# Hybrid sequence model: attention, recurrent, cross-attention, MLP, and two mixed-branch layers

A Trainium2 kernel in Tile, and a series of changes to it. Each change is traced through the code, then its result is given.

Weights stream through DMA in blocks, and each is split into a high and a low part, so that `mm3` forms a near-fp32 product from three matmuls in PSUM. Projection generators such as `lin` and `lin_t` yield between groups of matmuls, and `drive` advances the active generators, among them `attention` and `cross`, once at every such yield of a projection that it runs. Except for a last pair under `fine`, the results of a `lin` pair are not used at once: `lin` puts the consumer in `self.pend` and a later `flush` calls it, while `defer` and `tick` postpone norm statistics and rope work by a counted number of ticks. SBUF tiles share slots by tag, 16 for `g4` and 10 for `h2`. Semaphores are generated from the order in which the code traces the accesses to a tile, so a read is protected only by writes traced before it.

## The inputs

The reference program's inputs, by name, type and shape:

~~~text
x: float32 [1, 256, 1024]
mem: float32 [1, 256, 1024]
positions: int32 [1, 256]
norm_mix_g: float32 [1, 1024]
w_in: float32 [1, 1024, 2560]
conv_w: float32 [1, 4, 512]
conv_b: float32 [1, 512]
rg_a_w: float32 [1, 2, 8, 64, 64]
rg_a_b: float32 [1, 2, 8, 64]
rg_x_w: float32 [1, 2, 8, 64, 64]
rg_x_b: float32 [1, 2, 8, 64]
rg_lambda: float32 [1, 2, 512]
w_out: float32 [1, 1024, 1024]
norm_cross_g: float32 [1, 1024]
norm_mem_g: float32 [1, 1024]
w_cq: float32 [1, 1024, 512]
w_ck: float32 [1, 1024, 512]
w_cv: float32 [1, 1024, 512]
w_co: float32 [1, 512, 1024]
norm_mlp_g: float32 [1, 1024]
w_mlp_in: float32 [1, 1024, 4096]
w_mlp_out: float32 [1, 4096, 1024]
norm_final_g: float32 [1024]
ln_mix_2: float32 [2, 1024]
w_in_2: float32 [2, 1024, 6944]
mla_g_qa_2: float32 [2, 384]
mla_w_uq_2: float32 [2, 384, 384]
mla_g_kva_2: float32 [2, 128]
mla_w_ukv_2: float32 [2, 128, 512]
mla_g_qn_2: float32 [2, 96]
mla_g_kn_2: float32 [2, 96]
diff_g_qn_2: float32 [2, 32]
diff_g_kn_2: float32 [2, 32]
diff_lq1_2: float32 [2, 32]
diff_lk1_2: float32 [2, 32]
diff_lq2_2: float32 [2, 32]
diff_lk2_2: float32 [2, 32]
diff_g_sub_2: float32 [2, 64]
hgrn_lb_logits_2: float32 [2, 2, 256]
hgrn_g_on_2: float32 [2, 64]
w_branch_2: float32 [2, 4, 256, 1024]
w_out_2: float32 [2, 1024, 1024]
ln_ffn_2: float32 [2, 1024]
w_gate_up_2: float32 [2, 1024, 5632]
w_down_2: float32 [2, 2816, 1024]
~~~

## The kernel

This version passes the check below. Parts that the changes do not touch are left out, as marked.

~~~python
import math
from contextlib import ExitStack
import numpy as np
import concourse.bass as bass
import concourse.tile as tile
from concourse import mybir
F32 = mybir.dt.float32
F32R = mybir.dt.float32r
BF16 = mybir.dt.bfloat16
I32 = mybir.dt.int32
U8 = mybir.dt.uint8
AF = mybir.ActivationFunctionType
OP = mybir.AluOpType
AX = mybir.AxisListType.X
PSUM = bass.MemoryType.PSUM
T = 256
D = 1024
KD = D // 128
EPS = 1e-6
FF2 = 2816
TB = 8
LAYERS = 2
BRANCHES = (1, 0, 2, 3)
OUT_ORDER = (4, 5, 6, 7, 0, 1, 2, 3)
NL, NX = 3, 4
NW = 5
SB = 8
WARM = 36
G4, H2 = 16, 10
A0, A1 = 2, 4
X0, X1 = 1, 5
D0, D1 = 2, 4
M0, M1 = 1, 2
HA, HR, HM, HN = 200, 100, 100, 400
OFF = {}
_o = 0
for _n, _w in (("c_q", 384), ("c_kv", 128), ("k_rope", 32), ("fnet", 256), ("dq", 256), ("dk", 256),
               ("dv", 256), ("hq", 256), ("hi", 256), ("hff", 256), ("hfb", 256), ("hg", 256),
               ("gate", 4096)):
    OFF[_n] = (_o, _w)
    _o += _w
def _cols(name):
    o, w = OFF[name]
    return np.arange(o, o + w)
def _forget_cols():
    f, b = _cols("hff").reshape(4, 64), _cols("hfb").reshape(4, 64)
    return np.stack([f, b], 1).reshape(-1)
def _krope_cols():
    o, _ = OFF["k_rope"]
    t1, t2 = np.arange(o, o + 16), np.arange(o + 16, o + 32)
    return np.concatenate([t2, t1, t2, t1, t1, t2, t1, t2])
def plan():
    p = []
    r = np.arange
    def f(key, idx, cols, order=None):
        p.append((key, idx, cols, "F" if order is None else order))
    def t(key, idx, cols):
        p.append((key, idx, cols, "T"))
    t("w_in", (0,), 1536 + r(512))
    f("w_in", (0,), r(512))
    f("w_in", (0,), 512 + r(512))
    t("w_in", (0,), 1024 + r(512))
    f("w_in", (0,), 2048 + r(512))
    f("w_ck", (0,), r(512))
    f("w_out", (0,), r(1024), OUT_ORDER)
    f("w_cq", (0,), r(512))
    t("w_cv", (0,), r(512))
    f("w_co", (0,), r(1024))
    f("w_mlp_in", (0,), r(4096))
    f("w_mlp_out", (0,), r(1024))
    for l in range(LAYERS):
        f("w_in_2", (l,), _forget_cols())
        t("w_in_2", (l,), _cols("fnet"))
        for n in ("hq", "hg", "dq", "dk", "c_kv"):
            f("w_in_2", (l,), _cols(n))
        f("w_in_2", (l,), _krope_cols())
        f("w_in_2", (l,), _cols("c_q"))
        t("w_in_2", (l,), np.concatenate([_cols("hi"), _cols("dv")]))
        for n in BRANCHES:
            w = 1024 if n != BRANCHES[-1] else 256
            for o in range(0, 1024, w):
                f("w_in_2", (l,), _cols("gate")[n * 1024 + o:n * 1024 + o + w])
                f("w_branch_2", (l, n), o + r(w))
        f("w_out_2", (l,), r(1024))
        f("w_gate_up_2", (l,), np.concatenate(
            [np.concatenate([j * 128 + r(128), FF2 + j * 128 + r(128)]) for j in range(FF2 // 128)]))
        f("w_down_2", (l,), r(1024))
    return p
def stream_array(inp):
    tiles = []
    for key, idx, cols, kind in plan():
        w = np.asarray(inp[key])[idx][:, cols]
        k, n = w.shape
        w = w.reshape(k // 128, 128, n)
        if not isinstance(kind, str):
            w, kind = w[list(kind)], "F"
        if kind == "F":
            w = w.reshape(k // 128, 128, n // 128, 128).transpose(2, 0, 1, 3).reshape(-1, 128, 128)
        else:
            w = w.reshape(k // 128, 128, n // 128, 128).transpose(0, 2, 1, 3).reshape(-1, 128, 128)
        tiles.append(w)
    a = np.concatenate(tiles, axis=0)
    assert a.shape[0] % TB == 0, a.shape
    return np.ascontiguousarray(a.reshape(-1, TB, 128, 128).transpose(0, 2, 1, 3)).reshape(-1, 128, TB * 128)
class Cols:
    def __init__(self):
        self.at, self.parts, self.n = {}, [], 0
    def add(self, name, a):
        a = np.ascontiguousarray(a, dtype=np.float32).reshape(128, -1)
        self.at[name] = (self.n, a.shape[1])
        self.parts.append(a)
        self.n += a.shape[1]
    def array(self):
        return np.concatenate(self.parts, axis=1)
def fm(v):
    v = np.asarray(v)
    return np.moveaxis(v.reshape((v.shape[0] // 128, 128) + v.shape[1:]), 0, 1)
def rep(v, n):
    return np.tile(np.asarray(v), n)
def mla_rows(odd):
    plain = np.arange(64)
    a, b = 64 + np.arange(16), 80 + np.arange(16)
    return np.concatenate([a, b, b, a, plain] if odd else [plain, a, b, b, a])
def params(inp):
# ... lines 125 to 129 left out
    c.add("invf", np.tile((f32(10000.0) ** (-np.arange(32, dtype=f32) / f32(32))).astype(f32), 4))
# ... lines 131 to 154 left out
def small_weights(inp, l):
    uq = np.asarray(inp["mla_w_uq_2"][l])
    cols = np.concatenate([h * 96 + mla_rows(h % 2) for h in range(4)])
    uq = uq[:, cols].reshape(3, 128, 512).transpose(1, 0, 2).reshape(128, 1536)
    ukv = np.asarray(inp["mla_w_ukv_2"][l])
    kn = np.concatenate([h * 128 + np.arange(64) for h in range(4)])
    return np.concatenate([uq, ukv[:, kn], ukv[:, kn + 64]], axis=1)
def gate_blocks(inp):
    a = [np.asarray(inp[n])[0].reshape(2, 4, 2, 64, 64) for n in ("rg_a_w", "rg_x_w")]
    a = np.stack(a, 0)
    return np.ascontiguousarray(a.transpose(3, 4, 0, 1, 2, 5)).reshape(2, 64, 16, 64)
def constants():
# ... lines 167 to 169 left out
    c.add("sgn", np.tile(np.repeat([-1.0, 1.0], 32), 2))
    c.add("ssum", np.tile(np.eye(64), (2, 2)))
# ... lines 172 to 210 left out
def masks():
    s = np.arange(128)
    m = np.zeros((128, 7, 128))
    for li in range(7):
        b = 1 << li
        m[:, li] = (s[:, None] // (2 * b) == s[None] // (2 * b)) & (s[:, None] // b != s[None] // b)
    return m.reshape(128, 7 * 128).astype(np.uint8)
def bc(ap, shape):
    return ap.to_broadcast(shape)
class Kern:
    def __init__(self, ctx, tc, a, pcols, ccols, depth=5, ahead=2):
# ... lines 222 to 225 left out
        pool = lambda n, b, **k: ctx.enter_context(tc.tile_pool(name=n, bufs=b, **k))
# ... lines 227 to 248 left out
    def g4(self, name, dt=F32, shape=None):
        return self.gp.tile(shape or [128, 4, T], dt, name=name, tag="g4", bufs=G4)
    def small(self, name, n, dt=F32):
        return self.sp.tile([128, 16], dt, name=name, tag="small", bufs=24)[:, :n]
    def ps(self, name):
        return self.px.tile([128, 512], F32, name=name, tag="px")
    def pso(self, name):
        return self.po.tile([128, 512], F32, name=name, tag="po")
    def psl(self, name):
        return self.pl.tile([128, 512], F32, name=name, tag="pl")
    def C(self, name):
        o, n = self.cc.at[name]
        return self.ct[:, o:o + n]
    def G(self, name):
        o, n = self.pc.at[name]
        return self.pt[:, o:o + n]
    def _dma(self):
        if self.nd >= self.nblk:
            return
        w = self.wp.tile([128, TB * 128], F32, name="w", tag="w", bufs=NW)
# ... lines 269 to 278 left out
    def _split(self):
# ... lines 280 to 286 left out
        hi = self.wp.tile([128, SB * 128], F32R, name="whi", tag="whi", bufs=4)[:, :size * 128]
        lo = self.wp.tile([128, SB * 128], F32R, name="wlo", tag="wlo", bufs=4)[:, :size * 128]
# ... lines 289 to 304 left out
    def segment(self, key, idx, ncols, kind):
        assert self.plan[self.seg] == (key, idx, ncols, kind), (self.plan[self.seg], key, idx, ncols, kind)
        self.seg += 1
    def mm3(self, out, wh, wl, xh, xl, first, last, shared=False):
        mm = self.nc.tensor.matmul
        mm(out, wh, xh, start=first, stop=False, skip_group_check=shared)
        mm(out, wh, xl, start=False, stop=False, skip_group_check=shared)
        mm(out, wl, xh, start=False, stop=last, skip_group_check=shared)
    def split(self, hi, lo, src, scale=1.0):
        nc = self.nc
        nc.scalar.activation(hi, src, AF.Copy, scale=scale)
        if isinstance(scale, float) and scale == 1.0:
            nc.vector.tensor_tensor(lo, src, hi.bitcast(F32), op=OP.subtract)
        else:
            nc.vector.scalar_tensor_tensor(lo, src, scale, hi.bitcast(F32), op0=OP.mult, op1=OP.subtract)
    def rpow(self, name, src, n, mul, add):
        v = self.small("v", n)
        self.nc.vector.tensor_scalar(v, src, mul, add, op0=OP.mult, op1=OP.add)
        r = self.small(name, n)
        self.last_pow = self.nc.gpsimd.tensor_tensor(r, v, self.mhalf[:, :n], op=OP.pow)
        return r
    def bcast(self, r, cols, name):
        out = self.ps(name).rearrange("p (c t) -> p c t", t=T)
        for i, s in enumerate(cols):
            for h in range(2):
# ... lines 330 to 333 left out
                else:
                    src = self.sp.tile([128, n, 128 // n], F32, name="rep", tag="rep", bufs=4)
# ... lines 336 to 340 left out
    def token_sums(self, ps, squares):
        for h in range(2):
            for i, (s, e) in enumerate(squares):
                self.nc.tensor.matmul(ps[:, h], s[:, h * 128:h * 128 + 128], e,
                                      start=(i == 0), stop=(i == len(squares) - 1))
class Norm:
    def __init__(self, K, n=KD, eng=None):
        self.K, self.n, self.k, self.filled = K, n, 0, 0
        self.eng = eng or K.nc.vector
        self.acc = None
    def square(self, src, scale=None):
        K = self.K
# ... lines 353 to 362 left out
        self.filled += n
        if self.filled % 2 == 0:
            sq = self.sq
            K.defer(lambda: self.add(sq))
    def add(self, sq):
        K = self.K
        self.k += 2
        if self.acc is None:
            self.acc = sq
        else:
            self.eng.tensor_tensor(self.acc, self.acc, sq, op=OP.add)
        if self.k == self.n:
            a = self.acc
            self.eng.tensor_tensor(a[:, 0], a[:, 0], a[:, 1], op=OP.add)
    def sums(self):
        K = self.K
        assert self.k == self.n
        st = K.ps("ss")[:, :2]
        K.token_sums(st.rearrange("p (h n) -> p h n", h=2), [(self.acc[:, 0], K.C("ones")[:, :1])])
        return st
    def spread(self, r, name):
        K = self.K
        p = K.bcast(r.rearrange("p (h n) -> p h n", h=2), [slice(0, 1)], name + "p")
        b = K.sp.tile([128, T], F32, name=name + "b", tag="rb", bufs=3)
        K.nc.scalar.activation(b, p[:, 0, :], AF.Copy)
        return b
def run(gen):
    for _ in gen:
        pass
def interleave(filler, gens):
    gens = list(gens)
    fill = iter(filler)
    more = True
    while more or gens:
        if more:
            more = next(fill, StopIteration) is not StopIteration
        gens = [g for g in gens if next(g, StopIteration) is not StopIteration]
def advance(gens):
    return [g for g in gens if next(g, StopIteration) is not StopIteration]
def urgent(tc, gen, offset):
    while True:
        with tc.high_priority(offset):
            if next(gen, StopIteration) is StopIteration:
                return
        yield
class Body(Kern):
    def h2(self, name, dt=F32):
        return self.gp.tile([128, 2, T], dt, name=name, tag="h2", bufs=H2)
    def own(self, name, shape=None):
        return self.gp.tile(shape or [128, 2, T], F32, name=name, tag=name, bufs=1)
    def defer(self, f, n=1):
        while len(self.deferred) <= n:
            self.deferred.append([])
        self.deferred[n].append(f)
    def tick(self):
        if self.deferred:
            for f in self.deferred.pop(0):
                f()
    def boundary(self):
        self.tick()
        self.flush()
    def flush(self):
        p, self.pend = self.pend, []
        for f, a in p:
            f(*a)
    def lin(self, key, idx, M, act, consume, K=KD, fine=False, half=False, m0=0):
        self.segment(key, idx, M * 128, "F")
        for m in range(0, M, 2):
            n = min(2, M - m)
            ps = self.psl("pl").rearrange("p (c t) -> p c t", c=2)
            one = fine and m + 2 >= M
            for c in range(n):
                for k in range(K):
                    wh, wl = self.wtile()
                    xh, xl = act(k)
                    self.mm3(ps[:, c, :], wh, wl, xh, xl, k == 0, k == K - 1)
                self.tick()
                if c == n - 1 or one or half:
                    self.flush()
                if one:
                    consume(m0 + m + c, ps[:, c:c + 1], 1)
                if half and c < n - 1:
                    yield
            if n == 1:
                self.tick()
            if not one:
                self.pend.append((consume, (m0 + m, ps[:, :n], n)))
            yield
    def lin_w(self, key, idx, M, act, consume, K=KD, fine=False):
        self.segment(key, idx, M * 128, "F")
        mm = self.nc.tensor.matmul
        for m in range(0, M, 2):
            ps = self.pw.tile([128, 2, 2, T], F32, name="pw", tag="pw")
            one = fine and m + 2 >= M
            for c in range(2):
                for k in range(K):
                    wh, wl = self.wtile()
                    x = act(k)
                    mm(ps[:, c], wh, x, start=k == 0, stop=False, skip_group_check=True)
                    mm(ps[:, c, 0], wl, x[:, 0], start=False, stop=k == K - 1, skip_group_check=True)
                self.tick()
                if c == 1 or one:
                    self.flush()
                if one:
                    consume(m + c, ps[:, c:c + 1], 1)
            if not one:
                self.pend.append((consume, (m, ps, 2)))
            yield
    def joined(self, ps, n, name):
        t = self.h2(name)[:, :n]
        self.nc.scalar.activation(t, ps[:, :, 1], AF.Copy)
        self.nc.vector.tensor_tensor(t, ps[:, :, 0], t, op=OP.add)
        return t
    def lin_k(self, key, idx, M, act, consume, K=KD):
        self.segment(key, idx, M * 128, "T")
        ps = [self.ps("plk").rearrange("p (c t) -> p c t", c=2) for _ in range(M // 2)]
        for k in range(K):
            wh, wl = self.wtile(M)
            xh, xl = act(k)
            for c in range(M):
                s = slice(c * 128, c * 128 + 128)
                self.mm3(ps[c // 2][:, c % 2], wh[:, s], wl[:, s], xh, xl, k == 0 and c % 2 == 0, k == K - 1, True)
            if k >= K - 2:
                self.tick()
        for c in range(0, M, 2):
            self.pend.append((consume, (c, ps[c // 2], 2)))
        yield
    def lin_t(self, key, idx, ncols, act, consume, K=KD, steps=2):
        self.segment(key, idx, ncols, "T")
        ps = [self.psl("pl") for _ in range(2)]
        mm = self.nc.tensor.matmul
        for k in range(K):
            wh, wl = self.wtile(ncols // 128)
            xh, xl = act(k)
            for h in range(2):
                o = ps[h][:, :ncols]
                s = slice(h * 128, h * 128 + 128)
                mm(o, xh[:, s], wh, start=(k == 0), stop=False)
                mm(o, xh[:, s], wl, start=False, stop=False)
                mm(o, xl[:, s], wh, start=False, stop=(k == K - 1))
            if k % 2:
                self.boundary()
                if k < K - 1 and (k + 1) % (K // steps) == 0:
                    yield
        for h in range(2):
            consume(h, ps[h][:, :ncols])
        yield
    def drive(self, items):
        active = []
        for it in items:
            what, g = it if isinstance(it, tuple) else ("run", it)
            if what in ("start", "begin"):
                if what == "start":
                    self.flush()
                active.append(g)
            elif what == "need":
                self.flush()
                run(g)
            else:
                for _ in (g() if what == "lin" else g):
                    active = advance(active)
    def softmax(self, ps, scale, bias=None, normalize=True):
# ... lines 525 to 551 left out
    def times(self, p, r):
        for q in range(2):
            self.nc.scalar.activation(p[:, q], p[:, q], AF.Copy, scale=r[:, q:q + 1])
# ... lines 555 to 563 left out
    def swap(self, src, n):
        s = self.h2("sw")
        for b in range(0, 128, n):
            o = b ^ n
            self.nc.sync.dma_start(s[o:o + n], src[b:b + n])
        return s
    def square(self, src, name="sq"):
        s = self.h2(name)
        self.nc.scalar.activation(s, src, AF.Square)
        return s
    def setup(self):
        nc, a, cst = self.nc, self.a, self.cst
        self.h = cst.tile([128, KD, T], F32, name="h")
        self.misc = cst.tile([128, 512], F32, name="misc")
        self.pt = cst.tile([128, a["P"].shape[1]], F32, name="pt")
        self.ct = cst.tile([128, a["C"].shape[1]], F32, name="ct")
        self.xx = cst.tile([128, KD, 2, T], F32R, name="xx")
        self.xh, self.xl = self.xx[:, :, 0], self.xx[:, :, 1]
        z = cst.tile([128, 128], BF16, name="warm")
# ... lines 583 to 598 left out
    def setup_late(self):
        nc, a, cst = self.nc, self.a, self.cst
        self.gb = [self.g4(f"gb{i}", shape=[128, 8, 128]) for i in range(2)]
        for i in range(2):
            nc.gpsimd.memset(self.gb[i], 0.0)
            for s in range(2):
                nc.sync.dma_start(self.gb[i][64 * s:64 * s + 64, :, 64 * s:64 * s + 64],
                                    a["gw"][s, :, 8 * i:8 * i + 8])
    def load_mem(self):
        self.mem = [self.g4(f"mem{i}") for i in range(2)]
        for i in range(2):
            self.nc.sync.dma_start(self.mem[i], self.a["memT"][:, 4 * i:4 * i + 4])
    def derived(self):
# ... lines 612 to 616 left out
        nc.vector.tensor_tensor(ab, t, lam, op=OP.max)
        one = self.misc[:, 16:24]
        nc.gpsimd.memset(one, math.e)
        nab = self.small("l2", 8)
        nc.vector.tensor_scalar(nab, ab, -1.0, None, op0=OP.mult)
        u = self.small("l3", 8)
        nc.gpsimd.tensor_tensor(u, one, nab, op=OP.pow)
        d = self.small("l4", 8)
        nc.vector.tensor_scalar(d, u, 2.0, None, op0=OP.add)
# ... lines 626 to 652 left out
    def rope_tables(self):
# ... lines 654 to 657 left out
        def new():
            n[0] += 1
            return buf[(n[0] - 1) // 16][:, (n[0] - 1) % 16]
        def ts(x, s1, s2, o0, o1):
            y = new()
            g.tensor_scalar(y, x, s1, s2, op0=o0, op1=o1)
            return y
        def tt(x, y, op):
            z = new()
            g.tensor_tensor(z, x, y, op=op)
            return z
        MAGIC = 12582912.0
        def rnd(x, s):
            return ts(ts(x, s, MAGIC, OP.mult, OP.add), -MAGIC, 1.0, OP.add, OP.mult)
        def mul(x, s):
            return ts(x, s, 0.0, OP.mult, OP.add)
        C = (6.283203125, -1.7818063497543335e-05, 2.430837753308879e-10)
# ... lines 675 to 684 left out
        def turns(k, parts):
            w = mul(k, parts[0])
            w = tt(w, rnd(w, 1.0), OP.subtract)
            w = tt(w, mul(k, parts[1]), OP.add)
            return tt(w, mul(k, parts[2]), OP.add)
# ... lines 690 to 707 left out
        self.rope = cst.tile([128, 2, T], F32, name="rope")
    def rope_spread(self):
# ... lines 710 to 713 left out
        sel = self.gp.tile([128, 4, 128], F32, name="sel", tag="h2", bufs=H2)
# ... lines 715 to 723 left out
    def prep(self, src, k0, norm, g, xh, xl, n):
        for k in range(k0, k0 + n):
            self.split(xh[:, k], xl[:, k], src[:, k], scale=g[:, k:k + 1])
        norm.square(src[:, k0:k0 + n])
    def act(self, xh, xl):
        return lambda k: (xh[:, k], xl[:, k])
    def norm_later(self, norm, name, at=2, width=D):
        out = {}
        def first():
            out["r"] = self.rpow(name + "r", norm.sums(), 2, 1.0 / width, EPS)
        def second():
            out["b"] = norm.spread(out["r"], name)
        def ahead(f):
            with self.tc.high_priority(HN):
                f()
        self.defer(lambda: ahead(first), at)
        self.defer(lambda: ahead(second), at + 1)
        return out
    def bT(self, b, c=2):
        return b.rearrange("p (o t) -> p o t", o=1).to_broadcast([128, c, T])
    def block1(self):
        nc = self.nc
        V = nc.vector
# ... lines 747 to 749 left out
        for j in range(8):
            self.prep(h, j, n1, self.G("norm_mix_g"), self.xh, self.xl, 1)
        r1 = self.norm_later(n1, "n1", 1)
        self.derived()
        tables = self.rope_tables()
# ... lines 755 to 779 left out
        def c_u(k, ps, n):
            V.tensor_tensor(ut[:, k:k + n], ps, self.bT(r1["b"], n), op=OP.mult)
# ... lines 782 to 789 left out
            def f(k, ps, n):
                qe = self.h2("qe")
                V.tensor_tensor(qe, ps, self.bT(r1["b"]), op=OP.mult)
                sw = self.swap(qe, 32)
                def later():
                    V.tensor_tensor(qe, qe, self.bT(self.rope[:, 0]), op=OP.mult)
                    V.tensor_tensor(sw, sw, self.bT(self.rope[:, 1]), op=OP.mult)
                    V.tensor_tensor(dst[:, k:k + 2], qe, sw, op=OP.add)
                self.defer(later)
# ... lines 799 to 859 left out
        def late():
            self.load_mem()
            for _ in range(3):
                yield
            self.rope_spread()
            yield
        yt = self.g4("yt")
        def c_y(k, ps, n):
            y = yt[:, k:k + 2]
            V.tensor_tensor(y, ps, self.bT(r1["b"]), op=OP.mult)
            w = self.h2("yw")
            nc.scalar.activation(w, y, AF.Square, scale=math.sqrt(0.044715))
            V.scalar_tensor_tensor(w, w, 1.0, y, op0=OP.add, op1=OP.mult)
            nc.scalar.activation(w, w, AF.Tanh, scale=math.sqrt(2 / math.pi))
            V.scalar_tensor_tensor(y, w, 1.0, y, op0=OP.add, op1=OP.mult)
        vv = self.g4("vv", shape=[128, 2, 512])
        def c_v(half, ps):
            nc.scalar.activation(vv[:, half], ps, AF.Copy, scale=r1["r"][:, half:half + 1])
        mix_h = [self.g4(f"mxh{i}", F32R) for i in range(2)]
        mix_l = [self.g4(f"mxl{i}", F32R) for i in range(2)]
        lnc = self.h2("lnc")
        o, n = self.cc2.at["lnc"]
        nc.sync.dma_start(lnc.rearrange("p q t -> p (q t)"), self.a["C2"][:, o:o + n])
        def attention():
            yield
            live = {}
            po = None
            for s in range(8 + A1):
                if s < 8:
                    c, r0 = divmod(s, 2)
                    r = slice(64 * r0, 64 * r0 + 64)
                    ps = self.ps("sc").rearrange("p (q t) -> p q t", q=2)
                    for q in range(2):
                        nc.tensor.matmul(ps[:, q], qr[r, c, q * 128:q * 128 + 128], kr[r, c], start=True, stop=True)
                    live[s] = self.softmax(ps, 0.125, lnc)[0]
                if 0 <= s - A0 < 8:
                    live[s - A0] = self.transpose_p(live[s - A0])
                if 0 <= s - A1:
                    hd = s - A1
                    if hd % 4 == 0:
                        po = self.pso("po").rearrange("p (c t) -> p c t", c=2)
                    pt = live.pop(hd)
                    o = po[64 * (hd % 2):64 * (hd % 2) + 64, (hd // 2) % 2]
                    for k in range(2):
                        nc.tensor.matmul(o, vv[:, k, hd * 64:hd * 64 + 64], pt[:, k], start=(k == 0), stop=(k == 1))
                    if hd % 4 == 3:
                        i = 2 * (hd // 4)
                        self.split(mix_h[0][:, i:i + 2], mix_l[0][:, i:i + 2], po)
                yield
        def rec():
            for i in (0, 2):
                y = yt[:, i:i + 2]
                V.tensor_tensor(y, y, self.hh[:, i:i + 2], op=OP.mult)
                self.split(mix_h[1][:, i:i + 2], mix_l[1][:, i:i + 2], y, scale=0.5)
            yield
        ck = self.g4("ck")
        cv = self.g4("cv", shape=[128, 2, 512])
        mact = lambda k: (mh[k // 4][:, k % 4], ml[k // 4][:, k % 4])
        def c_ck(k, ps, n):
            V.tensor_tensor(ck[:, k:k + 2], ps, self.bT(rm["b"]), op=OP.mult)
        def c_cv(half, ps):
            nc.scalar.activation(cv[:, half], ps, AF.Copy, scale=rm["r"][:, half:half + 1])
        lw = lambda c: self.lin("w_in", (0,), 4, x, c, half=True)
        mp = mem_prep()
        at = urgent(self.tc, attention(), HA)
        self.drive([("begin", late()), ("begin", rg), lw(c_rope(qr)), ("begin", mp), lw(c_rope(kr)),
                    ("start", at), self.lin_t("w_in", (0,), 512, x, c_v, steps=4), lw(c_y),
                    self.lin("w_ck", (0,), 4, mact, c_ck, half=True), ("need", rg), ("need", rec()), ("need", at)])
        self.flush()
        n2 = Norm(self)
        xact = self.act(self.xh, self.xl)
        def residual(norm, g, scale=None, also=None):
            def f(k, ps, n):
                hs = h[:, k:k + n]
                if scale is None:
                    V.tensor_tensor(hs, ps, hs, op=OP.add)
                else:
                    t = self.joined(ps, n, "rs")
                    V.tensor_tensor(t, t, self.bT(scale["b"], n), op=OP.mult)
                    V.tensor_tensor(hs, hs, t, op=OP.add)
                self.prep(h, k, norm, g, self.xh, self.xl, n)
                if also:
                    also[0].square(hs, also[1][:, k:k + n])
            return f
        self.residual = residual
        xmix = lambda k: (mix_h[OUT_ORDER[k] // 4][:, k % 4], mix_l[OUT_ORDER[k] // 4][:, k % 4])
        run(self.lin("w_out", (0,), 8, xmix,
                     residual(n2, self.G("norm_cross_g")), fine=True))
        self.flush()
        r2 = self.norm_later(n2, "n2", 1)
        cq = self.g4("cq")
        def c_cq(k, ps, n):
            V.tensor_tensor(cq[:, k:k + n], ps, self.bT(r2["b"], n), op=OP.mult)
        ch, cl = self.g4("ch", F32R), self.g4("cl", F32R)
        def cross():
            yield
            yield
            live = {}
            po = None
            for s in range(4 + X1):
                if s < 4:
                    ps = self.ps("sc").rearrange("p (q t) -> p q t", q=2)
                    for q in range(2):
                        nc.tensor.matmul(ps[:, q], cq[:, s, q * 128:q * 128 + 128], ck[:, s], start=True, stop=True)
                    live[s] = self.softmax(ps, float(128 ** -0.5))[0]
                if 0 <= s - X0 < 4:
                    live[s - X0] = self.transpose_p(live[s - X0])
                if 0 <= s - X1:
                    hd = s - X1
                    if hd % 2 == 0:
                        po = self.pso("po").rearrange("p (c t) -> p c t", c=2)
                    pt = live.pop(hd)
                    for k in range(2):
                        nc.tensor.matmul(po[:, hd % 2], cv[:, k, hd * 128:hd * 128 + 128], pt[:, k],
                                         start=(k == 0), stop=(k == 1))
                    if hd % 2:
                        self.split(ch[:, hd - 1:hd + 1], cl[:, hd - 1:hd + 1], po)
                yield
        at = urgent(self.tc, cross(), HA)
        self.drive([("begin", at), self.lin("w_cq", (0,), 4, xact, c_cq, half=True),
                    self.lin_t("w_cv", (0,), 512, mact, c_cv, steps=4), ("need", at)])
        n3 = Norm(self)
        run(self.lin("w_co", (0,), 8, self.act(ch, cl), residual(n3, self.G("norm_mlp_g")), K=4, fine=True))
        self.flush()
        r3 = self.norm_later(n3, "n3")
        hid = [self.g4(f"hd{i}", F32R, [128, 2, 2, T]) for i in range(16)]
        def c_mlp(k, ps, n):
            t = self.joined(ps, n, "rl")
            t2 = self.h2("rl2")
            V.scalar_tensor_tensor(t2, t, 0.0, t, op0=OP.max, op1=OP.mult)
            self.split(hid[k // 2][:, :, 0], hid[k // 2][:, :, 1], t2)
        run(self.lin_w("w_mlp_in", (0,), 32, lambda k: self.xx[:, k], c_mlp))
        self.flush()
        b3 = r3["b"]
        V.tensor_tensor(b3, b3, b3, op=OP.mult)
        n4, n5 = Norm(self), Norm(self)
        gg = self.misc[:, 240:248]
        V.tensor_tensor(gg, self.G("norm_final_g"), self.G("ln_mix0"), op=OP.mult)
        run(self.lin_w("w_mlp_out", (0,), 8, lambda k: hid[k // 2][:, k % 2],
                     residual(n4, gg, scale=r3, also=(n5, self.G("norm_final_g"))), K=32, fine=True))
        self.flush()
        return n4, n5
    def between(self, n4, n5):
        V, h = self.nc.vector, self.h
        out = {}
        def first():
            r4 = self.rpow("n4r", n4.sums(), 2, 1.0 / D, EPS)
            s = self.small("n5s", 2)
            V.tensor_tensor(s, n5.sums(), r4, op=OP.mult)
            V.tensor_tensor(s, s, r4, op=OP.mult)
            r5 = self.rpow("n5r", s, 2, 1.0 / D, EPS)
            out["r4"] = r4
            out["r"] = self.small("n45", 2)
            V.tensor_tensor(out["r"], r5, r4, op=OP.mult)
        def second():
            out["b"] = n4.spread(out["r"], "n45")
            out["b4"] = n4.spread(out["r4"], "n4")
        def third():
            for k in range(KD):
                V.scalar_tensor_tensor(h[:, k], h[:, k], self.G("norm_final_g")[:, k:k + 1], out["b4"],
                                       op0=OP.mult, op1=OP.mult)
                if k % 2:
                    yield
        self.defer(first, 2)
        self.defer(second, 3)
        self.closing = third()
        return out
    def hgrn_bounds(self):
        V = self.nc.vector
        lb = self.G("lb").rearrange("p (l n) -> p l n", l=2)
        d = self.small("lbd", 4)
        V.tensor_tensor(d, lb[:, 1], lb[:, 0], op=OP.subtract)
        t = self.small("lbt", 4)
        self.nc.scalar.activation(t, d, AF.Tanh, scale=0.5)
        self.cA = self.misc[:, 200:208].rearrange("p (a b) -> p a b", a=2)
        self.cB = self.misc[:, 208:216].rearrange("p (a b) -> p a b", a=2)
        V.memset(self.cA[:, 0], 0.5)
        V.memset(self.cB[:, 0], 0.5)
        V.tensor_scalar(self.cB[:, 1], t, -0.25, 0.25, op0=OP.mult, op1=OP.add)
        V.tensor_scalar(self.cA[:, 1], t, 0.25, 0.75, op0=OP.mult, op1=OP.add)
        self.cN = self.misc[:, 216:224].rearrange("p (a b) -> p a b", a=2)
        V.tensor_scalar(self.cN, self.cB, -1.0, None, op0=OP.mult)
    def diff_lambdas(self):
        nc, V = self.nc, self.nc.vector
        lq = self.h2("lq")
        lq = lq.rearrange("p c t -> p (c t)")[:, :256]
        a = self.a["lq"]
        nc.sync.dma_start(lq, bass.AP(tensor=a.tensor, offset=a.offset, ap=[[0, 128], [1, 256]]))
        q = lq.rearrange("p (l n i d) -> p l n i d", l=2, n=2, i=2)
        pr = self.h2("lqp").rearrange("p c t -> p (c t)")[:, :128].rearrange("p (l n d) -> p l n d", l=2, n=2)
        for l in range(2):
            V.tensor_tensor(pr[:, l], q[:, l, :, 0], q[:, l, :, 1], op=OP.mult)
        sm = self.small("lqs", 4)
        V.tensor_reduce(sm, pr.rearrange("p l n d -> p (l n) d"), AX, OP.add)
        e = self.small("lqe", 4)
        ec = self.misc[:, 224:228]
        nc.gpsimd.memset(ec, math.e)
# ... lines 1057 to 1062 left out
    def layer(self, l, rx, nxt):
        nc = self.nc
        V = nc.vector
# ... lines 1066 to 1074 left out
        tabs, dt = self.g4("tabs"), self.g4("dt")
        o, _ = self.cc2.at["qtab"]
        nc.sync.dma_start(tabs[:, :3].rearrange("p c t -> p (c t)"), self.a["C2"][:, o:o + 3 * T])
        o, _ = self.cc2.at["dcos"]
        nc.sync.dma_start(dt[:, 0:3:2], bass.AP(tensor=self.a["C2"].tensor, offset=self.a["C2"].offset + o,
                                                ap=[[self.a["C2"].shape[1], 128], [0, 2], [1, T]]))
# ... lines 1081 to 1094 left out
        def out_split(n, src):
            i, o = divmod(2 * n, 4)
            self.split(oh[i][:, o:o + 2], ol[i][:, o:o + 2], src)
        def scaled(dst):
            def f(k, ps, n):
                V.tensor_tensor(dst[:, k:k + n], ps, self.bT(rx["b"], n), op=OP.mult)
            return f
# ... lines 1102 to 1107 left out
        vh = self.g4("vh", shape=[128, 2, 512])
        at = [self.g4(f"at{i}", shape=[128, 8, 128]) for i in range(2)]
        tots = [self.sp.tile([128, 512 >> i], F32, name=f"tot{i}", tag=f"tot{i}", bufs=1) for i in range(2)]
        def c_forget(k, ps, n):
# ... lines 1112 to 1119 left out
        def c_hq(j, ps, n):
            for par in range(2):
                r, o = slice(64 * par, 64 * par + 64), slice(64 - 64 * par, 128 - 64 * par)
                V.tensor_tensor(q0[r, par::2], ps[r], rx["b"][r].rearrange("p (o t) -> p o t", o=1)
                                .to_broadcast([64, 2, T]), op=OP.mult)
                nc.scalar.activation(q0[o, par::2], q0[r, par::2], AF.Copy)
        def c_hg(j, ps, n):
            V.tensor_tensor(hgt, ps, self.bT(rx["b"]), op=OP.mult)
            nc.scalar.activation(hgt, hgt, AF.Tanh, scale=0.5)
        def hgrn():
            ad, ao = at
            V.tensor_tensor(hq, q0, fz, op=OP.mult)
            yield
# ... lines 1133 to 1144 left out
            mk = self.sp.tile([128, 1024], U8, name="mk", tag="rb", bufs=3)[:, :896]
            nc.sync.dma_start(mk, self.a["M"])
            for li in range(7):
                B = 1 << li
                nb = 512 // B
                qz = self.gp.tile([128, 4, T], F32, name="qz", tag="qz", bufs=2)
                nc.gpsimd.memset(qz, 0.0)
                for z in range(2):
                    half = lambda a: a[rows[z]].rearrange("p h (n s b) -> p (h n) s b", s=2, b=B)[:, :, 1 - z]
                    nc.scalar.activation(half(qz), half(hq), AF.Copy)
                for hp in range(2):
                    ps = self.ps("ph").rearrange("p (k t) -> p k t", k=4)
# ... lines 1157 to 1163 left out
                    def view(a, o, *dims):
                        a = a[rows[z]]
                        return bass.AP(tensor=a.tensor, offset=a.offset + o, ap=[list(a.ap[0]), *dims])
# ... lines 1167 to 1213 left out
            def stack(dst, src, order):
                parts = [self.h2("dhi", F32R), self.h2("dlo", F32R)]
                self.split(*parts, src)
                for r0 in range(4):
                    for i, p in enumerate(order):
                        nc.sync.dma_start(dst[r0 // 2][32 * i:32 * i + 32, r0 % 2::2].bitcast(F32),
                                          parts[p][32 * r0:32 * r0 + 32].bitcast(F32))
# ... lines 1221 to 1260 left out
        def c_kv(j, ps, n):
            V.tensor_tensor(ckv, ps[:, 0], rx["b"], op=OP.mult)
        def c_kr(j, ps, n):
            V.tensor_tensor(kro, ps[:, 0], rx["b"], op=OP.mult)
# ... lines 1265 to 1360 left out
        fx = self.own("fx")
        def c_vh(half, ps):
            nc.scalar.activation(vh[:, half], ps, AF.Copy, scale=rx["r"][:, half:half + 1])
        def c_fx(half, ps):
            nc.scalar.activation(fx[:, half], ps, AF.Copy, scale=rx["r"][:, half:half + 1])
        def fnet():
            dft = self.own("dft")
            o, _ = self.cc2.at["dft"]
            nc.sync.dma_start(dft.rearrange("p s n -> p (s n)"), self.a["C2"][:, o:o + 2 * T])
            pf = self.ps("pf").rearrange("p (c t) -> p c t", c=2)
# ... lines 1371 to 1389 left out
        L = (l,)
# ... lines 1391 to 1393 left out
        def c_gate(n, m):
            if m == 0:
                gates[n] = [self.g4(f"gt{i}") for i in range(2)]
            def f(k, ps, c):
                t = self.h2("gz")
                V.tensor_tensor(t, ps, self.bT(rx["b"]), op=OP.mult)
                i, o = divmod(k, 4)
                nc.scalar.activation(gates[n][i][:, o:o + 2], t, AF.Tanh, scale=0.5)
            return f
# ... lines 1403 to 1418 left out
        mixers = {n: urgent(self.tc, m, HM) for n, m in ((3, hgrn()), (2, diff()), (0, mla()), (1, fnet()))}
        items = [self.lin(k2, L, 4, x, c_forget), self.lin_t(k2, L, 256, x, c_fx), ("start", mixers[1]), self.lin(k2, L, 2, x, c_hq), ("start", mixers[3]),
                 self.lin(k2, L, 2, x, c_hg), self.lin(k2, L, 2, x, scaled(dqe)), self.lin(k2, L, 2, x, scaled(dke)),
                 ("start", mixers[2]),
                 self.lin(k2, L, 1, x, c_kv), self.lin(k2, L, 1, x, c_kr), self.lin(k2, L, 3, x, scaled(cq)),
                 ("start", mixers[0]),
                 self.lin_t(k2, L, 512, x, c_vh)]
        for n in BRANCHES:
            if n == BRANCHES[2] and self.closing:
                items.append(("begin", self.closing))
                self.closing = None
            M = 8 if n != BRANCHES[-1] else 2
            for m in range(0, 8, M):
                items.append(("lin", lambda n=n, m=m, M=M: self.lin(k2, L, M, x, c_gate(n, m), m0=m)))
                items.append(("need", mixers[n]))
                items.append(("lin", lambda n=n, m=m, M=M: self.lin(
                    "w_branch_2", (l, n), M,
                    lambda k: (oh[n // 2][:, 2 * (n % 2) + k], ol[n // 2][:, 2 * (n % 2) + k]), c_merge(n, m),
                    K=2, m0=m)))
        self.drive(items)
        self.flush()
        n6 = Norm(self)
        run(self.lin("w_out_2", L, 8, lambda k: (mh[k // 4][:, k % 4], ml[k // 4][:, k % 4]),
                     self.residual(n6, self.G(f"ln_ffn{l}")), fine=True))
        self.flush()
        r6 = self.norm_later(n6, "n6")
        fw = [self.g4(f"fw{i}", F32R, [128, 2, 2, T]) for i in range(11)]
        def c_glu(k, ps, n):
            t = self.joined(ps, n, "gl")
            V.tensor_tensor(t[:, 0], t[:, 0], r6["b"], op=OP.mult)
            nc.scalar.activation(t[:, 0], t[:, 0], AF.Silu)
            V.tensor_tensor(t[:, 1], t[:, 0], t[:, 1], op=OP.mult)
            f = fw[k // 4][:, k // 2 % 2]
            self.split(f[:, 0], f[:, 1], t[:, 1])
# ... lines 1453 to 1471 left out
    def block2(self, n4, n5, out):
# ... lines 1473 to 1476 left out
        for l in range(LAYERS):
# ... lines 1478 to 1482 left out
                def f(k, ps, n):
                    t = self.joined(ps, n, "rs")
                    V.tensor_tensor(t, t, self.bT(r6["b"], n), op=OP.mult)
                    V.tensor_tensor(t, t, h[:, k:k + n], op=OP.add)
                    self.nc.sync.dma_start(out[:, k:k + n], t)
# ... lines 1488 to 1490 left out
            if not last:
                rx = self.norm_later(norm, "nx")
def emit(tc, a, pcols, ccols, out):
    with ExitStack() as ctx:
        K = Body(ctx, tc, a, pcols, ccols)
        K.block2(*K.block1(), out)
# ... lines 1497 to 1512 left out
def kernel(**inputs):
# ... lines 1514 to 1518 left out
    for name, x in arr.items():
        x = np.ascontiguousarray(x)
        arrays[f"in_{name}_dram"] = x
        a[name] = nc.dram_tensor(f"in_{name}_dram", x.shape, mybir.dt.from_np(x.dtype), kind="ExternalInput").ap()
    out = nc.dram_tensor("out_0_dram", (128, KD, T), F32, kind="ExternalOutput").ap()
# ... lines 1524 to 1529 left out
~~~

## The check

Each version is built for the chip and then run in the instruction-level simulator with its race detector on. The run must end, and the outputs must be finite and agree with the reference within bounds. A version can fail by a data race (a PSUM bank conflict among them), a semaphore race, a deadlock, NaN or inf, wrong values, a read of memory that it has not written, or a refusal by the build. The simulator fills memory that was never written with NaN and refuses most reads of bytes that still belong to an earlier tile. Tile gives a tile its slot at its first write; tiles of one tag take their slots in the order in which the code first writes them, while other ready work may be reordered; a deadlock over slots is found when the kernel is built.

## Change 1, to the kernel above

~~~diff
--- before.py
+++ after.py
@@ -28,7 +28,7 @@
 WARM = 36
 G4, H2 = 16, 10
 A0, A1 = 2, 4
-X0, X1 = 1, 5
+X0, X1 = 1, 3
 D0, D1 = 2, 4
 M0, M1 = 1, 2
 HA, HR, HM, HN = 200, 100, 100, 400
@@ -437,7 +437,7 @@
                     xh, xl = act(k)
                     self.mm3(ps[:, c, :], wh, wl, xh, xl, k == 0, k == K - 1)
                 self.tick()
-                if c == n - 1 or one or half:
+                if c == n - 1 or one:
                     self.flush()
                 if one:
                     consume(m0 + m + c, ps[:, c:c + 1], 1)
@@ -946,7 +946,7 @@
         run(self.lin("w_out", (0,), 8, xmix,
                      residual(n2, self.G("norm_cross_g")), fine=True))
         self.flush()
-        r2 = self.norm_later(n2, "n2", 1)
+        r2 = self.norm_later(n2, "n2")
         cq = self.g4("cq")
         def c_cq(k, ps, n):
             V.tensor_tensor(cq[:, k:k + n], ps, self.bT(r2["b"], n), op=OP.mult)
@@ -976,7 +976,7 @@
                         self.split(ch[:, hd - 1:hd + 1], cl[:, hd - 1:hd + 1], po)
                 yield
         at = urgent(self.tc, cross(), HA)
-        self.drive([("begin", at), self.lin("w_cq", (0,), 4, xact, c_cq, half=True),
+        self.drive([self.lin("w_cq", (0,), 4, xact, c_cq, half=True), ("start", at),
                     self.lin_t("w_cv", (0,), 512, mact, c_cv, steps=4), ("need", at)])
         n3 = Norm(self)
         run(self.lin("w_co", (0,), 8, self.act(ch, cl), residual(n3, self.G("norm_mlp_g")), K=4, fine=True))
~~~

The change starts `cross` after the `w_cq` projection instead of before it, lowers `X1` to 3, drops the extra flush under `half` in `lin`, and computes `r2` one tick later. Two things are to be checked: whether `r2["b"]` is set before any flush calls `c_cq`, and whether `c_cv` has written `cv` before `cross` issues its first matmul on `cv`.

`self.norm_later(n2, "n2")` uses `at=2`, which puts `first` in `self.deferred[2]` and `second`, the setter of `out["b"]`, in `self.deferred[3]`. The last `add` of `n2` sits in `self.deferred[1]`, one tick ahead of `first`. `lin` ticks once per column, so `second` runs at the fourth tick of `w_cq`, at `m = 2`, `c = 1`. Without `half` in the condition, the first pair of `c_cq` is flushed there, after `self.tick()`, and the second pair by `("start", at)`. Both calls find `r2["b"]`. The rope projections use `half` as well: their last `later` calls, for `kr`, now run at the second tick of the next `lin_t`, at `k = 3`, and `attention` first scores at the yield that follows.

`lin_t` with `steps=4` and eight `k` yields after `k` = 1, 3 and 5, and once more after both `consume(h, ps[h][:, :ncols])` calls. `cross` spends the first two yields on its opening ones, scores `s = 0` at the third and `s = 1` at the fourth. With `X1` at 3, `hd = 0` comes at `s = 3`, which runs under `("need", at)`. Both halves of `cv` are written in traced order before that step, so the matmuls wait for them.

Verdict: it passes the check.

Result: the version passed the check.

## Change 2, on top of change 1

This one passes the check and is taken as given; a later change starts from it.

~~~diff
--- before.py
+++ after.py
@@ -26,7 +26,7 @@
 NW = 5
 SB = 8
 WARM = 36
-G4, H2 = 16, 10
+G4, H2 = 16, 12
 A0, A1 = 2, 4
 X0, X1 = 1, 3
 D0, D1 = 2, 4
@@ -952,8 +952,6 @@
             V.tensor_tensor(cq[:, k:k + n], ps, self.bT(r2["b"], n), op=OP.mult)
         ch, cl = self.g4("ch", F32R), self.g4("cl", F32R)
         def cross():
-            yield
-            yield
             live = {}
             po = None
             for s in range(4 + X1):
~~~

## Change 3, to the kernel above

~~~diff
--- before.py
+++ after.py
@@ -437,7 +437,7 @@
                     xh, xl = act(k)
                     self.mm3(ps[:, c, :], wh, wl, xh, xl, k == 0, k == K - 1)
                 self.tick()
-                if c == n - 1 or one or half:
+                if c == n - 1 or one:
                     self.flush()
                 if one:
                     consume(m0 + m + c, ps[:, c:c + 1], 1)
~~~

The change stops `lin` from flushing pending consumers after the first column of a pair when `half` is set, while the yield at that point stays. Two things are to be checked: whether the deferred `later` of `c_rope` fills `qr` and `kr` before `attention` scores them, and whether `c_cq` writes `cq[:, 0]` before `cross` reads it at `s == 0`.

`self.defer(later)` uses `n=1`, so each `later` of `c_rope` runs at the second tick after its consumer. The first `kr` pair is now consumed after the fourth tick of its `lin`, and the second by the flush of `("start", at)`; both `qr` pairs come earlier. The two `later` calls for `kr` run at the second tick of the `lin_t`, at `k = 3`. `attention` spends the yield after `k = 1` on its opening one and scores `s = 0` at the yield after `k = 3`. This place holds.

`("begin", at)` puts `cross` ahead of `w_cq`, whose `lin` yields four times: after column 0 and at the end of each pair. Two yields go to the opening ones of `cross`, so `s = 0` falls after `m = 2`, `c = 0`. The first `c_cq` was appended to `self.pend` at the end of `m = 0`, and at this column neither `c == n - 1` nor `one` is true. It is called only at `c = 1`. The score matmul reads `cq[:, 0]` with no write traced before it and no slot given to `cq`.

Verdict: it reads memory that it has not written, or goes out of bounds.

Result: the version read memory that it had not written, or went out of bounds.

~~~text
RuntimeError: Attempt to read data for sbuf tensor cq_1761 (id: 273) accessed memory that's potentially conflicting with
  - s_756 (line 250, 
~~~

## Change 4, to the kernel above

~~~diff
--- before.py
+++ after.py
@@ -28,7 +28,7 @@
 WARM = 36
 G4, H2 = 16, 10
 A0, A1 = 2, 4
-X0, X1 = 1, 5
+X0, X1 = 1, 3
 D0, D1 = 2, 4
 M0, M1 = 1, 2
 HA, HR, HM, HN = 200, 100, 100, 400
~~~

The change lowers `X1` from 5 to 3, so each head of `cross` is multiplied with `cv` two steps sooner and the loop is two steps shorter. Two things are to be checked: whether `c_cv` has written `cv` by the step at which `cross` handles head 0, and whether `transpose_p` has replaced `live[hd]` before `live.pop(hd)` takes it.

`cross` begins before `w_cq` and advances at each yield. The four yields of that `lin` carry its two opening ones, then `s = 0` and `s = 1`. `lin_t` with `steps=4` yields after `k` = 1, 3 and 5, and a fourth time after the loop, when `consume` has called `c_cv` for both halves. So `s = 2` runs after `k = 1` and `s = 3` after `k = 3`. With `X1` at 3, `hd = s - X1` is 0 at that step, and the matmuls read `cv[:, 0]` and `cv[:, 1]` while `k` = 4 to 7 are still to come and no `c_cv` has been called. A read traced before the first write has nothing to wait for, and `cv` has no slot yet, so the bytes it reads are not its own.

`transpose_p` replaces `live[0]` at `s = 1`, because `X0` is 1, and `live.pop(hd)` takes it at `s = 3`; every other head keeps the same gap of two steps. That place holds, and the version stops at the read of `cv`.

Verdict: it reads memory that it has not written, or goes out of bounds.

Result: the version read memory that it had not written, or went out of bounds.

~~~text
RuntimeError: Attempt to read data for sbuf tensor cv_487 (id: 100) accessed memory that's potentially conflicting with
  - s_934 (line 250, 
~~~

## Change 5, on top of change 2

~~~diff
--- before.py
+++ after.py
@@ -26,7 +26,7 @@
 NW = 5
 SB = 8
 WARM = 36
-G4, H2 = 16, 12
+G4, H2 = 16, 10
 A0, A1 = 2, 4
 X0, X1 = 1, 3
 D0, D1 = 2, 4
@@ -974,7 +974,7 @@
                         self.split(ch[:, hd - 1:hd + 1], cl[:, hd - 1:hd + 1], po)
                 yield
         at = urgent(self.tc, cross(), HA)
-        self.drive([self.lin("w_cq", (0,), 4, xact, c_cq, half=True), ("start", at),
+        self.drive([("begin", at), self.lin("w_cq", (0,), 4, xact, c_cq, half=True),
                     self.lin_t("w_cv", (0,), 512, mact, c_cv, steps=4), ("need", at)])
         n3 = Norm(self)
         run(self.lin("w_co", (0,), 8, self.act(ch, cl), residual(n3, self.G("norm_mlp_g")), K=4, fine=True))
~~~

The change returns `H2` to 10 and begins `cross`, which has no opening yields, before the `w_cq` projection, so that it advances at each yield of that `lin`. Two things are to be checked: whether `c_cv` writes `cv` before `cross` multiplies head 0 with it, and whether `c_cq` writes each `cq[:, s]` before the score matmul of step `s`.

`self.lin("w_cq", (0,), 4, xact, c_cq, half=True)` yields four times: after column 0 and at the end of each of its two pairs. `cross` is active from the start and has no opening yields, so these yields carry `s` = 0, 1, 2 and 3. `hd = s - X1` is 0 at `s = 3`, before `lin_t` has issued anything and so before `c_cv` is called. That read of `cv` has no write before it, which is one fault. Its matmul also takes `pt`, made by `softmax` and `transpose_p` from the score of `s = 0`, so the score comes first.

The score of `s = 0` is issued at the yield after `m = 0`, `c = 0`. At that point the first `c_cq` is not even in `self.pend`; it is appended at the end of `m = 0` and called by the flush at `m = 2`, `c = 1`, after the third yield. The matmul thus reads `cq[:, 0]` while `cq`, which takes a `g4` slot at its first write, has none. The version stops at this read of `cq`.

Verdict: it reads memory that it has not written, or goes out of bounds.

Result: the version read memory that it had not written, or went out of bounds.

~~~text
RuntimeError: Attempt to read data for sbuf tensor cq_1761 (id: 273) accessed memory that's potentially conflicting with
  - yt_478 (line 250, 
~~~
